# A change to a kernel

A Trainium2 kernel in Tile for eight cores. Each change is traced through the code before it is run; then its result is given, and at the end why.

## The inputs

From the reference program:

~~~python
D_MODEL = 1024
BATCH = 1
SEQ = 256
DEPTH = 1
CHUNK = 64
N_META = 16
EPS = 1e-6
DN_HEADS = 8
DN_HEAD_DIM = 128
DN_QK = DN_HEADS * DN_HEAD_DIM
DN_V = DN_HEADS * DN_HEAD_DIM
CONV_WIDTH = 4
GLA_HEADS = 4
GLA_KEY_DIM = 128
GLA_VAL_DIM = 256
GLA_QK = GLA_HEADS * GLA_KEY_DIM
GLA_V = GLA_HEADS * GLA_VAL_DIM
GLA_RANK = 16
GLA_TAU = 16.0
N_GROUPS = 8
EXPERTS_PER_GROUP = 8
N_EXPERTS = N_GROUPS * EXPERTS_PER_GROUP
TOP_K = 2
D_EXPERT = 512
MOE_BLOCK = 256
IN_SPLITS = (DN_QK, DN_QK, DN_V, DN_V, DN_HEADS, DN_HEADS,
             GLA_QK, GLA_QK, GLA_V, GLA_V, GLA_RANK, D_MODEL, D_MODEL)
D_IN = sum(IN_SPLITS)
kernel_name = 'streaming_hybrid_deltanet_gla_hmoe'
_drawn_inputs = setup_float32
def setup_float32(seed: int = 0) -> dict:
    key = jax.random.key(0)
    ks = jax.random.split(key, 24)
    def nrm(k, shape, scale):
        return jax.random.normal(k, shape, jnp.float32) * scale
    def gain(k, shape):
        return 1.0 + 0.05 * jax.random.normal(k, shape, jnp.float32)
    dt = jnp.exp(jax.random.uniform(ks[5], (DEPTH, DN_HEADS), jnp.float32,
                                    minval=float(np.log(1e-3)), maxval=float(np.log(1e-1))))
    return {
        'x': nrm(ks[0], (BATCH, SEQ, D_MODEL), 1.0),
        'meta_tokens': nrm(ks[1], (N_META, D_MODEL), 1.0),
        'norm_mix': gain(ks[2], (DEPTH, D_MODEL)),
        'w_in': nrm(ks[3], (DEPTH, D_MODEL, D_IN), D_MODEL ** -0.5),
        'conv_dn': nrm(ks[4], (DEPTH, CONV_WIDTH, DN_QK * 2 + DN_V), CONV_WIDTH ** -0.5),
        'a_log': jnp.log(jax.random.uniform(ks[6], (DEPTH, DN_HEADS), jnp.float32, minval=1.0, maxval=16.0)),
        'dt_bias': dt + jnp.log(-jnp.expm1(-dt)),
        'norm_head_dn': gain(ks[7], (DEPTH, DN_HEAD_DIM)),
        'w_proj_dn': nrm(ks[8], (DEPTH, DN_V, D_MODEL), DN_V ** -0.5),
        'w_alpha': nrm(ks[9], (DEPTH, GLA_RANK, GLA_QK), GLA_RANK ** -0.5),
        'b_alpha': nrm(ks[10], (DEPTH, GLA_QK), 0.1),
        'norm_head_gla': gain(ks[11], (DEPTH, GLA_VAL_DIM)),
        'w_proj_gla': nrm(ks[12], (DEPTH, GLA_V, D_MODEL), GLA_V ** -0.5),
        'w_out': nrm(ks[13], (DEPTH, D_MODEL, D_MODEL), D_MODEL ** -0.5),
        'norm_ffn': gain(ks[14], (DEPTH, D_MODEL)),
        'w_group': nrm(ks[15], (DEPTH, D_MODEL, N_GROUPS), D_MODEL ** -0.5),
        'b_group': nrm(ks[16], (DEPTH, N_GROUPS), 0.01),
        'w_router': nrm(ks[17], (DEPTH, D_MODEL, N_EXPERTS), D_MODEL ** -0.5),
        'b_router': nrm(ks[18], (DEPTH, N_EXPERTS), 0.01),
        'w1': nrm(ks[19], (DEPTH, N_EXPERTS, D_MODEL, D_EXPERT), D_MODEL ** -0.5),
        'w3': nrm(ks[20], (DEPTH, N_EXPERTS, D_MODEL, D_EXPERT), D_MODEL ** -0.5),
        'w2': nrm(ks[21], (DEPTH, N_EXPERTS, D_EXPERT, D_MODEL), D_EXPERT ** -0.5),
        'norm_final': gain(ks[22], (D_MODEL,)),
    }
def setup_float32(seed=0):
    import zlib
    import numpy as np
    out = dict(_drawn_inputs(seed))
    spreads = {}
    factors = {'b_group': 5.026, 'b_router': 13.187, 'norm_head_gla': 2.69}
    for name, (base, spread) in spreads.items():
        noise = np.random.default_rng([zlib.crc32(name.encode()), seed]).standard_normal(out[name].shape)
        drawn = base * np.exp(spread * noise) if base else spread * noise
        out[name] = __import__('jax').numpy.asarray(drawn.astype(out[name].dtype))
    for name, factor in factors.items():
        out[name] = (out[name] * factor).astype(out[name].dtype)
    return out
def setup_inputs():
    return {k: jnp.asarray(v).astype(jnp.bfloat16) for k, v in setup_float32(0).items()}
~~~

## The kernel

This version passes the check below. Parts that the changes do not touch are left out, as marked.

~~~python
import numpy as np
from concourse import bass, mybir
F32 = mybir.dt.float32
BF = mybir.dt.bfloat16
HF = mybir.dt.float16
U32 = mybir.dt.uint32
I32 = mybir.dt.int32
AF = mybir.ActivationFunctionType
OP = mybir.AluOpType
AX = mybir.AxisListType
ALLC = ("core_a", "core_b", "hbm")
D = 1024
EPS = 1e-6
CAP = 64
GROUPS = [list(range(8))]
DUMP = None
def input_shard_spec():
    return {
        "a_log": (None, ALLC),
        "dt_bias": (None, ALLC),
        "w_alpha": (None, None, ("core_a", "core_b")),
        "b_alpha": (None, ("core_a", "core_b")),
# ... lines 23 to 33 left out
ARENA_BYTES = 194 * 1024
class Arena:
    def __init__(self, pool, size):
        self.pool, self.holes, self.held = pool, [(0, size)], {}
    def tile(self, shape, dt, name, top=False):
        n = mybir.dt.size(dt)
        for d in shape[1:]:
            n *= d
        n = -(-n // 32) * 32
        holes = list(enumerate(self.holes))
        for i, (o, sz) in holes[::-1] if top else holes:
            if sz >= n:
                if top:
                    self.holes[i:i + 1] = [(o, sz - n)] if sz > n else []
                    o = o + sz - n
                else:
                    self.holes[i:i + 1] = [(o + n, sz - n)] if sz > n else []
                t = self.pool.tile(shape, dt, name=name, offset=o)
                assert name not in self.held, name
                self.held[name] = (o, n)
                return t
        raise ValueError("arena full: %s %d %s" % (name, n, self.holes))
    def free(self, *names):
        for nm in names:
            self.holes.append(self.held.pop(nm))
        self.holes.sort()
        merged = []
        for o, n in self.holes:
            if merged and merged[-1][0] + merged[-1][1] == o:
                merged[-1] = (merged[-1][0], merged[-1][1] + n)
            else:
                merged.append((o, n))
        self.holes = merged
    def room(self, n):
        return any(sz >= n for _, sz in self.holes)
def kernel(tc, ins, outs):
    import contextlib
    nc = tc.nc
    V, S, G, T = nc.vector, nc.scalar, nc.gpsimd, nc.tensor
    out = outs[0]
    sq = nc.sync
    L = 272
    OFF = [0, 16, 144]
    NN = [16, 128, 128]
    es = contextlib.ExitStack()
    with es:
        cp = es.enter_context(tc.tile_pool(name="const", bufs=1))
        mp = Arena(es.enter_context(tc.tile_pool(name="arena", bufs=1)), ARENA_BYTES)
        banks = es.enter_context(contextlib.ExitStack())
        ps = [banks.enter_context(tc.tile_pool(name="ps", bufs=8, space=bass.MemoryType.PSUM))]
        def bank(dt=F32):
            return ps[-1].tile([128, 512 if dt == F32 else 1024], dt, tag="b", name="bk")
        def nosync(inst, *after):
            for a in after:
                tc.add_manual_dep(inst.ins, a.ins.name, mybir.DependencyInfo(mybir.DependencyClass.NoSync, mybir.DependencyReason.DATA), reason="issue order")
            return inst
        S.preload_act_table_set("natural_log_exp_and_others")
        x_t = mp.tile([128, 2, D], BF, name="x_t")
        x_m = mp.tile([16, D], BF, name="x_m")
# ... lines 93 to 95 left out
        S.dma_start(out=x_m[:], in_=ins["meta_tokens"][:, :])
        rwa = cp.tile([8, 128], BF, name="rwa")
        rwc = cp.tile([12, 128], BF, name="rwc")
        S.dma_start(out=rwa[0:8, :], in_=ins["norm_mix"][0, :].rearrange("(k p) -> k p", p=128))
        w_p = mp.tile([128, 8, 256], BF, name="w_p")
        def wproj(q, lo_, nm):
            return q.dma_start(out=w_p[lo_:lo_ + 64], in_=ins[nm][0].rearrange("(h q r) c -> q h (r c)", h=8, r=2))
        wproj(S, 0, "w_proj_dn")
        ci = mp.tile([128, 128], I32, name="ci")
        ri_ = mp.tile([128, 128], I32, name="ri_")
# ... lines 106 to 110 left out
        W = {}
        flight = []
        def paced(dma, nq=2, ahead=4):
            end = flight[-1][1] if flight else 0
            done = [d for d, e_ in flight if e_ <= end - ahead]
            if done:
                tc.add_manual_dep(dma.ins, done[-1].ins.name, mybir.DependencyInfo(mybir.DependencyClass.Sync, mybir.DependencyReason.DATA), reason="pacing")
            flight.append((dma, end + nq))
        def late(inst):
            return tc.keep_in_program_order(inst)
        def wload(name, off, n):
            w = mp.tile([128, 8, n], BF, name="w_" + name)
            paced(sq.dma_start(out=w[:], in_=ins["w_in"][0, :, bass.ds(off, n)].rearrange("(k p) c -> p k c", p=128)))
            W[name] = w
# ... lines 125 to 136 left out
        w_o = mp.tile([128, 8, 128], BF, name="w_o")
        paced(sq.dma_start(out=w_o[:], in_=ins["w_out"][0].rearrange("(p k) c -> p k c", p=128)))
        x_s = mp.tile([128, 2, 128], BF, name="x_s")
        w_ab = mp.tile([128, 8, 2], BF, name="w_ab")
        w_16 = mp.tile([128, 8, 16], BF, name="w_16")
        w_al = cp.tile([16, 128], BF, name="w_al")
        rwb = cp.tile([12, 128], BF, name="rwb")
        row = cp.tile([1, 1042], BF, name="row")
        w_r = cp.tile([128, 72], BF, name="w_r")
        b_r = cp.tile([128, 18], F32, name="b_r")
        g_fin = cp.tile([128, 512], BF, name="g_fin")
        pidc = cp.tile([128, 1], F32, name="pidc")
        ranks = nc.inline_tensor(np.arange(8, dtype=np.float32)[:, None], name="ranks")
        w_lr = mp.tile([128, 8, 16], BF, name="w_lr")
# ... lines 151 to 174 left out
        def stream(limit=96, reserve=0, after=None):
            while todo and limit:
                nm, e, q0 = todo[0]
                if (nm, e) not in we:
                    if not mp.room(8192 + reserve):
                        break
                    we[nm, e] = mp.tile([128, 8, 512] if nm != "w2" else [128, 4, D], BF, name="%s_%d" % (nm, e), top=True)
# ... lines 182 to 196 left out
                if after is not None:
                    tc.add_manual_dep(dma.ins, after.ins.name, mybir.DependencyInfo(mybir.DependencyClass.Sync, mybir.DependencyReason.DATA), reason="behind the exchange")
# ... lines 199 to 202 left out
        ENG = mybir.EngineType
        ms = tc.manual_schedule(engines={ENG.PE, ENG.Activation, ENG.DVE, ENG.Pool})
        ms.__enter__()
        epsc = cp.tile([128, 1], F32, name="epsc")
        V.memset(epsc[:], EPS)
        onesb = cp.tile([128, 128], BF, name="onesb")
        V.memset(onesb[:], 1.0)
        idh = cp.tile([128, 128], HF, name="idh")
        V.tensor_tensor(idh[:], ci[:], ri_[:], OP.is_equal)
        idb = cp.tile([128, 128], BF, name="idb")
        V.tensor_copy(idb[:], idh[:])
        C = {"ui": cp.tile([128, 128], F32, name="f_ui")}
        V.tensor_tensor(C["ui"][:], ci[:], ri_[:], OP.is_ge)
        Cb = {n: cp.tile([128, 128], BF, name="b_" + n) for n in ("ui", "gm")}
# ... lines 217 to 219 left out
        xo = mp.tile([128, 128], I32, name="xo")
        V.tensor_tensor(xo[:], ci[:], ri_[:], OP.bitwise_xor)
        below = mp.tile([128, 128], F32, name="below")
# ... lines 223 to 225 left out
        levT = mp.tile([128, 128], F32, name="levT")
        V.tensor_copy(levT[:], xo[:])
        lm = cp.tile([128, 7, 128], BF, name="lm")
        usb = cp.tile([128, 128], BF, name="usb")
        V.tensor_tensor(usb[:], ci[:], ri_[:], OP.is_gt)
        iof = cp.tile([128, 64], F32, name="iof")
        G.iota(iof[:], [[1, 64]], base=0, channel_multiplier=0, allow_small_or_imprecise_dtypes=True)
        slot = cp.tile([128, 8], F32, name="slot")
        G.iota(slot[0:64, :], [[CAP, 8]], base=0, channel_multiplier=1, allow_small_or_imprecise_dtypes=True)
        G.iota(slot[64:128, :], [[CAP, 8]], base=0, channel_multiplier=1, allow_small_or_imprecise_dtypes=True)
        def exp_(o, i, **kw):
            return S.activation(o, i, AF.Exp, **kw)
        def ln1p_(o, i):
            return S.activation(o, i, AF.Ln, bias=1.0)
        def sigmoid_(o, i):
            exp_(o, i, scale=-1.0)
            ln1p_(o, o)
            exp_(o, o, scale=-1.0)
        def rsqrt_(o, i, scale, n=128):
            S.activation(o, i, AF.Ln, scale=scale, bias=epsc[:n, :])
            return exp_(o, o, scale=-0.5)
        XT = [x_m[:, :], x_t[:, 0, :], x_t[:, 1, :]]
        junk = cp.tile([128, D], BF, name="junk")
        hT = mp.tile([128, 8, L], HF, name="hT")
        xn = mp.tile([128, 3, D], HF, name="xn")
        st = mp.tile([128, 3, 2], F32, name="st")
        jkm = mp.tile([16, D], BF, name="jkm")
        V.scalar_tensor_tensor(jkm[:], XT[0], 1.0, XT[0], OP.mult, OP.mult, accum_out=st[0:16, 0, 0:1])
        for t in (1, 2, 0):
            n = NN[t]
            if t:
                S.activation(junk[:n, :], XT[t], AF.Square, accum_out=st[:n, t, 0:1])
            rsqrt_(st[:n, t, 1:2], st[:n, t, 0:1], 1.0 / D, n)
            V.tensor_scalar(xn[:n, t, :], XT[t], st[:n, t, 1:2], None, OP.mult)
        def warm(n):
            pw0 = bank()
            for _ in range(n):
                T.matmul(pw0[:], onesb[:], onesb[:].unsqueeze(1).to_broadcast([128, 4, 128]), start=True, stop=True)
        warm(10)
        cola = cp.tile([128, 20], F32, name="cola")
# ... lines 266 to 285 left out
        def projT(w, m=128, lo=0):
            p = bank()
            for k in range(8):
                T.matmul(p[0:m, 0:L - lo], w[:, k, 0:m], hT[:, k, lo:L], start=(k == 0), stop=(k == 7))
            return p
        def ft(name, n=L, dt=F32):
            return mp.tile([128, n], dt, name=name)
# ... lines 293 to 300 left out
        CS = {"q": 0, "k": 1, "v": 2}
        def evac0(nm, p):
            S.copy(xc[nm][:, 3:], p[:, 0:L])
        def evac1(nm, p):
            S.activation(y[nm][:], p[:, 0:L], AF.Copy, scale=cwf[:, CS[nm], 3:4])
        def conv(nm):
            for j in range(3):
                V.scalar_tensor_tensor(y[nm][:], xc[nm][:, j:j + L], cwf[:, CS[nm], j:j + 1], y[nm][:], OP.mult, OP.add)
        def sig_steps(o, i):
            return [lambda: exp_(o, i, scale=-1.0), lambda: ln1p_(o, o), lambda: exp_(o, o, scale=-1.0)]
        def ssq(nm):
            p = bank()
            T.matmul(p[:, 0:L], onesb[:], sqq[nm][:], start=True, stop=True)
            return p
        ab = mp.tile([128, 3, 2], F32, name="ab")
        V.memset(ab[:], 0.0)
        gcc = mp.tile([128, 3], F32, name="gcc")
        V.memset(gcc[:], 0.0)
        pz, zst = {}, {}
        szr = mp.tile([128, 2, 2, 128], F32, name="szr")
        zr = mp.tile([128, 2, 256], F32, name="zr")
        def zproj(t):
            pz[t] = bank()
            for j, nm in ((0, "z"), (1, "r")):
                for k in range(8):
                    T.matmul(pz[t][:, j * 128:(j + 1) * 128], hT[:, k, OFF[t + 1]:OFF[t + 1] + 128], W[nm][:, k, :], start=(k == 0), stop=(k == 7))
        def zevac(t):
            S.copy(zr[:, t, :], pz[t][:, 0:256])
            th = ft("thz%d" % t, 256)
            zst[t] = sig_steps(th[:], zr[:, t, :]) + [
                lambda: G.tensor_tensor(szr[:, t].rearrange("p a b -> p (a b)"), th[:], zr[:, t, :], OP.mult)]
# ... lines 332 to 354 left out
        V.tensor_copy(ab[:, 1:3, :], pab[:, 2:6].rearrange("p (t c) -> p t c", t=2))
        S.activation(sqq["k"][:], sil["k"][:], AF.Square)
        evac0("v", pv_)
        evac1("v", pv_)
# ... lines 359 to 361 left out
        xa = mp.tile([128, 3], F32, name="xa")
# ... lines 363 to 370 left out
        onesf = cp.tile([128, 128], F32, name="onesf")
        V.memset(onesf[:], 1.0)
        seg = cp.tile([128, L], F32, name="seg")
# ... lines 374 to 376 left out
        qd2 = mp.tile([128, 2, 2, 128], HF, name="qd2")
        V.memset(qd2[:], 0.0)
        beta = mp.tile([128, 3], F32, name="beta")
        nea = mp.tile([128, 1], F32, name="nea")
        ax_ = mp.tile([128, 3], F32, name="ax_")
        gg = mp.tile([128, 3], F32, name="gg")
# ... lines 383 to 398 left out
        lrT = mp.tile([16, L], HF, name="lrT")
# ... lines 400 to 406 left out
        for t in range(3):
            n = NN[t]
            gb[t] = mp.tile([n, 128], F32, name="gb%d" % t)
            V.tensor_scalar(gb[t][0:n, :], onesf[0:n, :], gg[0:n, t:t + 1], None, OP.mult)
        pgc = bank()
        for t in range(3):
            n = NN[t]
            T.matmul(pgc[0:n, t:t + 1], C["ui"][0:n, 0:n], gg[0:n, t:t + 1], start=True, stop=True)
        pkk = {}
        for t in (1, 2):
            pkk[t] = bank()
            T.matmul(pkk[t][:, 0:128], knT[:, OFF[t]:OFF[t] + 128], knT[:, OFF[t]:OFF[t] + 128], start=True, stop=True)
        pb = bank()
        for t in range(3):
            n = NN[t]
            T.matmul(pb[:, OFF[t]:OFF[t] + n], gb[t][0:n, :], C["ui"][0:n, 0:n], start=True, stop=True)
        V.tensor_tensor(sil["q"][:], y["q"][:], sg["q"][:], OP.mult)
        V.tensor_copy(gcc[0:16, 0:1], pgc[0:16, 0:1])
        V.tensor_copy(gcc[:, 1:3], pgc[:, 1:3])
        ngc = mp.tile([128, 3], F32, name="ngc")
        V.tensor_scalar(ngc[:], gcc[:], -1.0, None, OP.mult)
        S.activation(sqq["q"][:], sil["q"][:], AF.Square)
        gcb = ft("gcb")
        V.tensor_copy(gcb[:], pb[:, 0:L])
        des = {}
        for t in (1, 2, 0):
            n = NN[t]
            de = mp.tile([n, n], F32, name="de%d" % t)
            V.tensor_scalar(de[0:n, 0:n], gcb[0:n, OFF[t]:OFF[t] + n], -1.0, ngc[0:n, t:t + 1], OP.mult, OP.subtract)
            V.tensor_scalar(de[0:n, 0:n], de[0:n, 0:n], 0.0, None, OP.min)
            exp_(de[0:n, 0:n], de[0:n, 0:n])
            des[t] = de
        pss = ssq("q")
        S.activation(ri["q"][:], pss[:, 0:L], AF.Ln, scale=1.0, bias=epsc[:])
        exp_(ri["q"][:], ri["q"][:], scale=-0.5)
        pkk[0] = bank()
        T.matmul(pkk[0][0:16, 0:16], knT[:, 0:16], knT[:, 0:16], start=True, stop=True)
        A = {}
        for t in (1, 2, 0):
            n = NN[t]
            A[t] = mp.tile([n, n], HF, name="A%d" % t)
            V.scalar_tensor_tensor(A[t][0:n, 0:n], pkk[t][0:n, 0:n], beta[0:n, t:t + 1], des[t][0:n, 0:n], OP.mult, OP.mult)
        ams = {}
        def amask(e, t, l0, l1):
            n = NN[t]
            am = mp.tile([n, l1 - l0, n], HF, name="am%d_%d" % (t, l0))
            e.tensor_tensor(am[0:n], A[t][0:n, 0:n].unsqueeze(1).to_broadcast([n, l1 - l0, n]), lm[0:n, l0:l1, 0:n], OP.mult)
            for l in range(l0, l1):
                ams[t, l] = am[0:n, l - l0, :]
        amask(V, 1, 0, 1)
        amask(V, 2, 0, 1)
        amask(V, 0, 0, 4)
        amask(G, 1, 1, 2)
        amask(G, 2, 1, 2)
        for l in range(2, 7):
            amask(G, 1, l, l + 1)
            amask(G, 2, l, l + 1)
        tp = bank(BF)
        T.transpose(tp[:, 0:12], rwb[:], idb[0:12, 0:12])
        colb = cp.tile([128, 12], F32, name="colb")
        V.tensor_copy(colb[:], tp[:, 0:12])
        tp = bank(BF)
        for r in range(2):
            for h in range(2):
                T.transpose(tp[h * 64:(h + 1) * 64, r * 12:(r + 1) * 12], rwb[:, r:128:2], idb[0:12, 0:12])
        colh = cp.tile([128, 2], F32, name="colh")
        for h in range(2):
            V.tensor_copy(colh[h * 64:(h + 1) * 64, :], tp[h * 64:(h + 1) * 64, 0:24].rearrange("p (r c) -> p r c", r=2)[:, :, 8 + h])
        DC = {}
        def level_a(lv):
            st_ = {"lv": lv, "ts": [t for t in (1, 2, 0) if 1 << lv < NN[t]], "nd": {}, "p": {}}
            for t in st_["ts"]:
                n = NN[t]
                st_["nd"][t] = mp.tile([n, 2, n], HF, name="D%d_%d" % (t, lv))
                st_["p"][t] = bank(HF if lv == 0 else F32)
                if lv == 0:
                    T.transpose(st_["p"][t][0:n, 0:n], ams[t, 0], idh[0:n, 0:n])
                else:
                    T.matmul(st_["p"][t][0:n, 0:n], ams[t, lv], DC[t][0:n, 0, :], start=True, stop=True)
            return st_
        def level_b(st_):
            lv = st_["lv"]
            st_["Q"] = {}
            for t in st_["ts"]:
                n = NN[t]
                if lv == 0:
                    V.tensor_tensor(st_["nd"][t][0:n, 1, :], idb[0:n, 0:n], ams[t, 0], OP.subtract)
                else:
                    q = mp.tile([n, n], HF, name="Q%d_%d" % (t, lv))
                    S.copy(q[0:n, 0:n], st_["p"][t][0:n, 0:n])
                    st_["Q"][t] = q
        def level_c(st_):
            lv = st_["lv"]
            for t in st_["ts"]:
                n = NN[t]
                nd = st_["nd"][t]
                if lv == 0:
                    V.tensor_tensor(nd[0:n, 0, :], idb[0:n, 0:n], st_["p"][t][0:n, 0:n], OP.subtract)
                else:
                    dc, q = DC[t], st_["Q"][t]
                    p1 = bank()
                    T.matmul(p1[0:n, 0:n], dc[0:n, 1, :], q[0:n, 0:n], start=True, stop=True)
                    if 2 << lv >= n:
                        V.tensor_tensor(nd[0:n, 0, :], dc[0:n, 0, :], p1[0:n, 0:n], OP.subtract)
                    else:
                        T.matmul(p1[0:n, n:2 * n], q[0:n, 0:n], dc[0:n, 1, :], start=True, stop=True)
                        V.tensor_tensor(nd[0:n], dc[0:n], p1[0:n, 0:2 * n].rearrange("p (a b) -> p a b", a=2), OP.subtract)
            DC.update(st_["nd"])
        class Gather:
            def __init__(self, **dst):
                self.dst = {n: d if type(d) is tuple else (d, n) for n, d in dst.items()}
                own = [n for n, (_, lead) in self.dst.items() if lead == n]
                self.es = contextlib.ExitStack()
                self.cc = self.es.enter_context(tc.collective(replica_groups=GROUPS, shared_outs=[d for d, _ in self.dst.values()], sems=len(own)))
                self.sem = dict(zip(own, self.cc.sems))
            def send(self, *parts):
                total = {}
                for n, src, *how in parts:
                    how = how[0] if how else {"repeat": "R p f -> S p R f"}
                    d, lead = self.dst[n]
                    inc = self.cc.remote_dma_broadcast_einops(d, src, remote_sem=self.sem[lead], **how)
                    got = total.setdefault(lead, [0, []])
                    got[0] += inc
                    got[1].append(d)
                for lead, (inc, ds) in total.items():
                    self.cc.wait_inc(self.sem[lead], inc, acquire=ds)
        DEAL = {"rearrange": "R p S f -> S p R f"}
        lv = level_a(0)
        level_b(lv)
        zproj(0)
        level_c(lv)
        qnT = ft("qnT", L, HF)
        V.scalar_tensor_tensor(qnT[:], sil["q"][:], 128.0 ** -0.5, ri["q"][:], OP.mult, OP.mult)
        conv("v")
        mp.free(*[a + b for a in ("xc", "y", "sg", "sil", "sqq", "ri", "w_") for b in "kq"], "w_v", "x_t", "x_m", "xn", "ci", "ri_", "xo", "below", "levT", "gb0", "gb1", "gb2", "de0", "de1", "de2")
        G1 = mp.tile([128, 8, 512], HF, name="G1")
        G2 = mp.tile([128, 8, 256], HF, name="G2")
        G3 = mp.tile([128, 8, 138], F32, name="G3")
        GE = mp.tile([128, 8, 16], HF, name="GE")
        GY = mp.tile([128, 4, 8, 64], HF, name="GY")
        S4 = mp.tile([128, 4, 8, 4], BF, name="S4")
        OB = mp.tile([128, 2, 2, 8, 64], BF, name="OB")
        pla = bank()
        T.matmul(pla[:, 0:L], w_al[:], lrT[:], start=True, stop=True)
        la, lab, bb = ft("la"), ft("lab"), ft("bb")
        zevac(0)
        zst[0][0]()
        lv = level_a(1)
        S.activation(lab[:], pla[:, 0:L], AF.Abs, bias=colb[:, 10:11])
        level_b(lv)
        V.tensor_scalar(la[:], pla[:, 0:L], colb[:, 10:11], None, OP.add)
        zproj(1)
        exp_(lab[:], lab[:], scale=-1.0)
        level_c(lv)
        ln1p_(lab[:], lab[:])
        a1, a2, a3 = sig_steps(sg["v"][:], y["v"][:])
        zst[0][1]()
        lv = level_a(2)
        level_b(lv)
        zevac(1)
        zst[1][0]()
        a1()
        V.scalar_tensor_tensor(la[:], la[:], 0.0, lab[:], OP.min, OP.subtract)
        pgm = bank()
        for k in range(8):
            T.matmul(pgm[0:16, 0:256], hT[:, k, 0:16], W["gv"][:, k, :], start=(k == 0), stop=(k == 7))
        level_c(lv)
        V.tensor_tensor_scan(bb[:], seg[:], la[:], 0.0, OP.mult, OP.add)
        a2()
        pgv = {}
        lv = level_a(3)
        level_b(lv)
        zst[0][2]()
        zst[0][3]()
        a3()
        b4 = bb[:, 16:L].rearrange("p (c j) -> p c j", j=64)
        dm = mp.tile([128, 4, 64], F32, name="dm")
        G.tensor_tensor(dm[:], b4, b4[:, :, 31:32].to_broadcast([128, 4, 64]), OP.subtract)
        dl = ft("dl")
        V.tensor_scalar(dl[:, 0:16], bb[:, 0:16], bb[:, 15:16], None, OP.subtract)
        V.tensor_tensor(dl[:, 16:L].rearrange("p (c j) -> p c j", j=64), b4, b4[:, :, 63:64].to_broadcast([128, 4, 64]), OP.subtract)
        pgv[0] = bank()
        for k in range(8):
            T.matmul(pgv[0][:, 0:256], hT[:, k, OFF[1]:OFF[1] + 128], W["gv"][:, k, :], start=(k == 0), stop=(k == 7))
        level_c(lv)
        eq, ek, eb, ekd = ft("eq", 256), ft("ek", 256), ft("eb", 256), ft("ekd")
        gvm = mp.tile([16, 256], HF, name="gvm")
        gv = mp.tile([128, 2, 256], HF, name="gv")
        V.tensor_copy(gvm[:], pgm[0:16, 0:256])
        V.tensor_tensor(sil["v"][:], y["v"][:], sg["v"][:], OP.mult)
        vT = sil["v"]
        zst[1][1]()
        lv = level_a(4)
        exp_(ekd[:], dl[:], scale=-1.0 / 16)
        level_b(lv)
        exp_(eb[:], bb[:, 16:L], scale=1.0 / 16)
        pgv[1] = bank()
        for k in range(8):
            T.matmul(pgv[1][:, 0:256], hT[:, k, OFF[2]:OFF[2] + 128], W["gv"][:, k, :], start=(k == 0), stop=(k == 7))
        level_c(lv)
        kdT = ft("kdT", L, HF)
        V.tensor_tensor(kdT[:], pk[:, 0:L], ekd[:], OP.mult)
        S.copy(gv[:, 0, :], pgv[0][:, 0:256])
        dmf = dm[:].rearrange("p c j -> p (c j)")
        sc = 128.0 ** -0.5
        tpn = {}
        for t in range(3):
            n = NN[t]
            tpn[t] = bank(HF)
            T.transpose(tpn[t][0:n, 0:128], knT[:, OFF[t]:OFF[t] + n], idh[:])
            T.transpose(tpn[t][0:n, 128:256], vT[:, OFF[t]:OFF[t] + n], idh[:])
        Eb = ft("Eb")
        egc = mp.tile([128, 3], F32, name="egc")
        bec = mp.tile([128, 3], F32, name="bec")
        eld = mp.tile([128, 3], F32, name="eld")
        exp_(egc[:], gcc[:])
        V.tensor_tensor(bec[:], egc[:], beta[:], OP.mult)
        for t in range(3):
            n = NN[t]
            exp_(eld[0:n, t:t + 1], gcc[0:n, t:t + 1], scale=-1.0, bias=gcb[0:n, OFF[t] + n - 1:OFF[t] + n])
        kb_tok, kd_tok, vb = {}, {}, {}
        for t in range(3):
            for d, nm in ((kb_tok, "kbt"), (kd_tok, "kdt"), (vb, "vb")):
                d[t] = mp.tile([128, 128], HF, name="%s%d" % (nm, t))
        def dn_ops(t, e):
            n = NN[t]
            if e is S:
                S.activation(kb_tok[t][0:n, :], tpn[t][0:n, 0:128], AF.Copy, scale=bec[0:n, t:t + 1])
                S.activation(kd_tok[t][0:n, :], tpn[t][0:n, 0:128], AF.Copy, scale=eld[0:n, t:t + 1])
                S.activation(vb[t][0:n, :], tpn[t][0:n, 128:256], AF.Copy, scale=beta[0:n, t:t + 1])
            else:
                V.tensor_scalar(kb_tok[t][0:n, :], tpn[t][0:n, 0:128], bec[0:n, t:t + 1], None, OP.mult)
                V.tensor_scalar(kd_tok[t][0:n, :], tpn[t][0:n, 0:128], eld[0:n, t:t + 1], None, OP.mult)
                V.tensor_scalar(vb[t][0:n, :], tpn[t][0:n, 128:256], beta[0:n, t:t + 1], None, OP.mult)
        lv = level_a(5)
        level_b(lv)
        dn_ops(0, S)
        dn_ops(1, S)
        zst[1][2]()
        zst[1][3]()
        tp = bank(HF)
        T.transpose(tp[0:16, 0:128], kdT[:, 0:16], idh[:])
        T.transpose(tp[:, 128:256], kdT[:, 16:144], idh[:])
        T.transpose(tp[:, 256:384], kdT[:, 144:272], idh[:])
        level_c(lv)
        kd_m = mp.tile([16, 128], HF, name="kd_m")
        V.tensor_copy(kd_m[:], tp[0:16, 0:128])
        kd = mp.tile([128, 2, 128], HF, name="kd")
        V.tensor_copy(kd[:].rearrange("p t c -> p (t c)"), tp[:, 128:384])
        pqk = {}
        QKT = {}
        dT = {}
        lv = level_a(6)
        level_b(lv)
        exp_(Eb[:], gcb[:])
        S.copy(gv[:, 1, :], pgv[1][:, 0:256])
        for t in (1, 2):
            pqk[t] = bank()
            T.matmul(pqk[t][:, 0:128], knT[:, OFF[t]:OFF[t] + 128], qnT[:, OFF[t]:OFF[t] + 128], start=True, stop=True)
        level_c(lv)
        Dtb = {t: DC[t][0:NN[t], 0, :] for t in range(3)}
        dn_ops(2, V)
        for t in (1, 2):
            dT[t] = ft("dT%d" % t, 128)
            V.tensor_scalar(dT[t][:], gcb[:, OFF[t]:OFF[t] + 128], gcc[:, t:t + 1], 0.0, OP.subtract, OP.min)
            exp_(dT[t][:], dT[t][:])
            G.tensor_tensor(dT[t][:], dT[t][:], Cb["ui"], OP.mult)
        qdT = ft("qdT", L, HF)
        G.tensor_tensor(qdT[:], qnT[:], Eb[:], OP.mult)
        G.memset(OB[:], 0.0)
        ag = Gather(o=G1[:], m=G2[:], h=G3[:], e=GE[:], y0=GY[:, 0], s0=S4[:, 0],
                    y1=GY[:, 1, :, 0:32], y2=GY[:, 2, :, 0:32], y3=GY[:, 3], z1=(GY[:, 1, :, 32:64], "y1"), z2=(GY[:, 2, :, 32:64], "y2"), **{"s%d" % b: (S4[:, b], "y%d" % b) for b in range(1, 4)},
                    **{"f%d%d" % (t, h): OB[:, t, h] for t in range(2) for h in range(2)})
        exp_(eq[:], dmf, scale=1.0 / 16)
        exp_(ek[:], dmf, scale=-1.0 / 16)
        mp.free("la", "lab", "yv", "sgv", "xcv", "dl", "thz0", "thz1", "zr", "w_gv", "w_gq", "w_gk", "w_z", "w_r", "lrT")
        sb, sf = {}, {}
        for c in range(4):
            sf[c], sb[c] = ft("sf%d" % c, 256), ft("sfb%d" % c, 256, BF)
        nwT = {}
        pw = {}
# ... lines 688 to 731 left out
        def headnorm(nm, p, n, dt_):
            s2 = mp.tile([128, 2], F32, name="s2" + nm)
            S.activation(junk[:, 0:n], p[:, 0:n], AF.Square, accum_out=s2[:, 0:1])
            rsqrt_(s2[:, 1:2], s2[:, 0:1], 1.0 / n)
            return s2
# ... lines 737 to 770 left out
        oT = mp.tile([128, 2, 256], HF, name="oT")
# ... lines 772 to 795 left out
        ms.__exit__(None, None, None)
        keep = ("oT", "G1", "G2", "G3", "GE", "GY", "S4", "OB", "siggd", "siggg", "w_p", "w_o", "x_s")
        mp.free(*[n for n in mp.held if n not in keep and n[:3] not in ("w1_", "w2_", "w3_")])
        tp = bank(BF)
        xsT = mp.tile([128, 256], F32, name="xsT")
# ... lines 801 to 803 left out
        gw = cp.tile([128, 72], F32, name="gw")
        V.tensor_scalar(gw[:], w_r[:], colb[:, 11:12], None, OP.mult)
        def keep_warm(n, gate=None):
            pw_ = bank()
            prev = None
            if gate is not None:
                prev = T.matmul(pw_[:, 0:8], onesb[:], gate, start=True, stop=True)
            for _ in range(n):
                m = T.matmul(pw_[:], onesb[:], lm[:, 0:4, :], start=True, stop=True)
                if prev is not None:
                    nosync(m, prev)
                prev = m
        ag.send(("o", oT[:].rearrange("p a b -> p (a b)")))
        stream(7, after=o_last)
        keep_warm(10)
# ... lines 819 to 826 left out
        m1 = mp.tile([128, 256], F32, name="m1")
        V.tensor_tensor(m1[:], pd[:, 0:256], sig["gd"][:], OP.mult)
        m2 = mp.tile([128, 256], F32, name="m2")
        V.tensor_tensor(m2[:], pg[:, 0:256], sig["gg"][:], OP.mult)
        mg = mp.tile([128, 256], HF, name="mg")
        mg_i = V.tensor_tensor(mg[:], m1[:], m2[:], OP.add)
        mp.free("G1", "oT", "siggd", "siggg", "m1", "m2", "w_p")
        ag.send(("m", mg[:], {"repeat": "R (a k) f -> S (R a) k f", "sizes": {"k": 8}}))
        stream(7, after=mg_i)
        pay = mp.tile([128, 138], F32, name="pay")
        payh = pay[:, 0:136].bitcast(HF)
        pe = mp.tile([128, 8, 16], HF, name="pe")
        hsT = mp.tile([128, 256], F32, name="hsT")
# ... lines 840 to 858 left out
        for t in range(2):
            S.activation(junk[:, 0:128], payh[:, t * 128:(t + 1) * 128], AF.Square, accum_out=pay[:, 136 + t:137 + t])
        prt3 = prt[:, 0:144].rearrange("p (t c) -> p t c", t=2)
        pay_i = V.tensor_copy(payh[:, 256:272].rearrange("p (t c) -> p t c", t=2), prt3[:, :, 0:8])
# ... lines 863 to 866 left out
        ps.append(es.enter_context(tc.tile_pool(name="ps2", bufs=6, space=bass.MemoryType.PSUM)))
        psy = es.enter_context(tc.tile_pool(name="psy", bufs=1, space=bass.MemoryType.PSUM))
        keep_warm(6)
        ag.send(("h", pay[:]), ("e", pe[:], DEAL))
        gate = [pay_i]
        stream(reserve=24576, after=gate.pop())
        h2 = G3[:, :, 0:128].bitcast(HF).rearrange("p r (t c) -> p r t c", t=2)
        def st2(name, shape=(), dt=F32):
            return mp.tile([128, 2] + list(shape), dt, name=name)
        def per8(a):
            return a.unsqueeze(2).to_broadcast([128, 2, 8])
        def iof8(n=8):
            return iof[:, 0:n].unsqueeze(1).to_broadcast([128, 2, n])
# ... lines 880 to 916 left out
        cnt = mp.tile([128, 1], F32, name="cnt")
        cnti = mp.tile([128, 1], I32, name="cnti")
        jk8, gsum, gw_ = mp.tile([128, 8], F32, name="jk8"), st2("gsum"), st2("gw_")
# ... lines 920 to 924 left out
        def gates_a():
            for t in range(2):
                V.scalar_tensor_tensor(ei[:, t, :], ple3[:, t, :], rs[:, t:t + 1], b_r[:, 8:16], OP.mult, OP.add)
            for t in range(2):
                V.max(mx2[:, t, :], ei[:, t, :])
            V.tensor_tensor(dv[:], mx2[:, :, 1], mx2[:, :, 0], OP.subtract)
            for t in range(2):
                exp_(jk8[:], lo[:, t, 0:8], bias=nm_[:, t:t + 1], accum_out=gsum[:, t:t + 1])
            rexp.append(exp_(dv[:], dv[:]))
        def gates_b():
# ... lines 935 to 942 left out
            V.tensor_tensor(gt[:], iof8(), per8(ti[:, :, 0]), OP.is_equal)
            V.tensor_tensor(gt2[:], iof8(), per8(ti[:, :, 1]), OP.is_equal)
            V.tensor_tensor(gt[:], gt[:], per8(g12[:, :, 0]), OP.mult)
            V.tensor_tensor(gt2[:], gt2[:], per8(g12[:, :, 1]), OP.mult)
            V.tensor_tensor(gth[:], gt[:], gt2[:], OP.add)
            V.tensor_reduce(cnt[:], p2[:, 0:8], AX.X, OP.max)
            V.tensor_scalar(cnti[:], cnt[:], CAP + 0.5, None, OP.is_gt)
        ob = mp.tile([128, 2, 2, 64], BF, name="ob")
        RES = 9216
        flag = []
        ALL5 = (ENG.PE, ENG.Activation, ENG.DVE, ENG.Pool, ENG.SP)
        def moe(b):
            before = set(mp.held)
            X = "_b%d" % b
            def mt(shape, dt, name):
                return mp.tile(shape, dt, name=name + X)
            if b:
                sb_ = mt([128, 2], F32, "slb")
                V.tensor_scalar(sb_[:], sl[:], -float(b * CAP), None, OP.add)
            else:
                sb_ = sl
            selr = mt([128, 2, CAP], HF, "selr")
            sel = mt([128, 2, CAP], BF, "sel")
            for t in range(2):
                V.tensor_scalar(selr[:, t, :], iof[:], sb_[:, t:t + 1], mr[:, t:t + 1], OP.is_equal, OP.mult)
            for t in range(2):
                G.tensor_scalar(sel[:, t, :], iof[:], sb_[:, t:t + 1], mine[:, t:t + 1], OP.is_equal, OP.mult)
            Y = [psy.tile([128, 512], F32, tag="Y%d" % c, name="Y%d" % c) for c in range(2)]
            xg = mt([128, 8, CAP], HF, "xg")
            px = {}
            for h in range(2):
                px[h] = bank()
                for k in range(4):
                    for t in range(2):
                        T.matmul(px[h][:, k * CAP:(k + 1) * CAP], h2[:, h * 4 + k, t, :], selr[:, t, :], start=(t == 0), stop=(t == 1))
            for t in range(2):
                for c in range(2):
                    for h in range(2):
                        T.matmul(Y[c][h * 64:(h + 1) * 64, 0:256], sel[:, t, :], h2[:, h * 4 + 2 * c:h * 4 + 2 * c + 2, t, :], start=(t == 0), stop=False)
            if b == 0:
                keep_warm(1)
            V.tensor_tensor(xg[:, 0:4, :], px[0][:, 0:256].rearrange("p (k s) -> p k s", k=4),
                            colb[:, 0:4].unsqueeze(2).to_broadcast([128, 4, CAP]), OP.mult)
            for k in range(4, 8):
                S.activation(xg[:, k, :], px[1][:, (k - 4) * CAP:(k - 3) * CAP], AF.Copy, scale=colb[:, k:k + 1])
            if b == 0:
                gates_a()
                gates_b()
            if b == 0:
                stream(reserve=RES, after=gate.pop() if gate else None)
            v1 = mt([128, 2], F32, "v1")
            v2 = mt([128, 2], F32, "v2")
            pos = mt([128, 2], F32, "pos")
            posb = mt([128, 2, 128], HF, "posb")
            pT = mt([128, 256], F32, "pT")
            us = mt([128, 8, 256], BF, "us")
            gsl = mt([64, 8], F32, "gsl")
            late(S.preload_act_table_set("silu_and_others"))
            ph, hid, hT_ = {}, {}, {}
            def load(e):
                if b == 0:
                    return
                for nm in ("w1", "w3", "w2"):
                    w = mp.tile([128, 8, 512] if nm != "w2" else [128, 4, D], BF, name="%s_%d%s" % (nm, e, X), top=True)
                    sq.dma_start(out=w[:], in_=ins[nm][0, e].rearrange("(k p) f -> p k f", p=128))
                    we[nm, e] = w
            def up(e, ks, lo_=0, hi=512):
                for k in ks:
                    for a, nm in ((0, "w1"), (1, "w3")):
                        T.matmul(ph[e][a * 64:(a + 1) * 64, lo_:hi], xg[:, k, :], we[nm, e][:, k, lo_:hi], start=(k == 0), stop=(k == 7))
            def act(e, lo_=0, hi=512):
                n = hi - lo_
                si = mt([64, n], F32, "si%d_%d" % (e, lo_))
                S.activation(si[:], ph[e][0:64, lo_:hi], AF.Silu)
                hid[e, lo_] = mt([64, n], BF, "hid%d_%d" % (e, lo_))
                V.scalar_tensor_tensor(hid[e, lo_][:], si[:], gsl[:, e:e + 1], ph[e][64:128, lo_:hi], OP.mult, OP.mult)
            def turn(e, lo_=0, hi=512):
                n = (hi - lo_) // 128
                pt = bank(BF)
                for f in range(n):
                    T.transpose(pt[:, f * 64:(f + 1) * 64], hid[e, lo_][:, f * 128:(f + 1) * 128], idb[0:64, 0:64])
                h_ = mt([128, n, CAP], BF, "hidT%d_%d" % (e, lo_))
                V.tensor_copy(h_[:].rearrange("p f s -> p (f s)"), pt[:, 0:n * 64])
                for f in range(n):
                    hT_[e, lo_ // 128 + f] = h_[:, f, :]
                mp.free("si%d_%d%s" % (e, lo_, X), "hid%d_%d%s" % (e, lo_, X))
            def down_part(e, f, c):
                for h in range(2):
                    T.matmul(Y[c][h * 64:(h + 1) * 64, 0:256], hT_[e, f], we["w2", e][:, f, h * 512 + c * 256:h * 512 + (c + 1) * 256],
                             start=False, stop=(e == 7 and f == 3))
            def down(e):
                for f in range(4):
                    for c in range(2):
                        down_part(e, f, c)
                sfx = "" if b == 0 else X
                mp.free("w1_%d%s" % (e, sfx), "w3_%d%s" % (e, sfx), "w2_%d%s" % (e, sfx))
                mp.free(*[n for n in mp.held if n.startswith("hidT%d_" % e)])
                if b == 0:
                    stream(reserve=RES, after=gate.pop() if gate else None)
            load(0)
            for e in range(8):
                if b == 0 and e == 3:
                    flag.append(nc.values_load(cnti[0:1, 0:1], min_val=0, max_val=1))
                if b == 0 and e == 6:
                    tc.switch_hint(dict.fromkeys(ALL5, flag[0]), 2, label="more")
                if e < 7:
                    load(e + 1)
                ph[e] = bank()
                up(e, range(0, 6))
                if e:
                    turn(e - 1)
                up(e, range(6, 8))
                if e == 0:
                    pg_ = bank()
                    for t in range(2):
                        T.matmul(pg_[0:64, 0:8], sel[:, t, :], gth[:, t, :], start=(t == 0), stop=(t == 1))
                    V.tensor_copy(gsl[:], pg_[0:64, 0:8])
                act(e)
                if e:
                    down(e - 1)
                else:
                    V.tensor_scalar(v1[:], sb_[:], 0.0, None, OP.is_ge)
                    V.tensor_scalar(v2[:], sb_[:], float(CAP), None, OP.is_lt)
                    V.tensor_tensor(v1[:], v1[:], v2[:], OP.mult)
                    V.scalar_tensor_tensor(pos[:], gi[:], float(CAP), sb_[:], OP.mult, OP.add)
                    V.scalar_tensor_tensor(pos[:], pos[:], 1.0, v1[:], OP.add, OP.mult)
                    V.tensor_scalar(pos[:], pos[:], -1.0, None, OP.add)
                    for t in range(2):
                        V.tensor_scalar(posb[:, t, :], onesf[:], pos[:, t:t + 1], None, OP.mult)
                if e == 1:
                    pp = bank()
                    for t in range(2):
                        T.matmul(pp[:, t * 128:(t + 1) * 128], posb[:, t, :], idh[:], start=True, stop=True)
                    V.tensor_copy(pT[:], pp[:, 0:256])
                if 2 <= e <= 5:
                    for r in (2 * e - 4, 2 * e - 3):
                        V.tensor_scalar(us[:, r, :], pT[:], slot[:, r:r + 1], None, OP.is_equal)
            late(S.preload_act_table_set("natural_log_exp_and_others"))
            turn(7)
            fo = mt([128, 8, 64], HF, "fo")
            sy = mt([128, 2], F32, "sy")
            syh = mt([128, 4], BF, "syh")
            for c in range(2):
                for f in range(4):
                    down_part(7, f, c)
                S.activation(junk[:, 0:256], Y[c][:, 0:256], AF.Square, accum_out=sy[:, c:c + 1])
                G.tensor_copy(syh[:, 2 * c:2 * c + 1], sy[:, c:c + 1])
                G.tensor_tensor(syh[:, 2 * c + 1:2 * c + 2], sy[:, c:c + 1], syh[:, 2 * c:2 * c + 1], OP.subtract)
                V.tensor_tensor(fo[:, 4 * c:4 * c + 4, :].rearrange("p r c -> p (r c)"), Y[c][:, 0:256], g_fin[:, c * 256:(c + 1) * 256], OP.mult)
            sfx = "" if b == 0 else X
            mp.free("w1_7" + sfx, "w3_7" + sfx, "w2_7" + sfx)
            mp.free(*[n for n in mp.held if n.startswith("hidT7_")])
            if b in (1, 2):
                ag.send(("s%d" % b, syh[:]), ("y%d" % b, fo[:, :, 0:32], DEAL), ("z%d" % b, fo[:, :, 32:64], DEAL))
            else:
                ag.send(("s%d" % b, syh[:]), ("y%d" % b, fo[:], DEAL))
            return us
        def finish(b, us, X):
            def mt(shape, dt, name):
                return mp.tile(shape, dt, name=name + X)
            po = {}
            sst = mt([128, 2], F32, "sst")
            rst = mt([128, 2], F32, "rst")
            pr = bank()
            for t in range(2):
                for r in range(8):
                    T.matmul(pr[:, 4 * t:4 * t + 4], us[:, r, t * 128:(t + 1) * 128], S4[:, b, r, :], start=(r == 0), stop=(r == 7))
            V.tensor_reduce(sst[:], pr[:, 0:8].rearrange("p (t c) -> p t c", t=2), AX.X, OP.add)
            rsqrt_(rst[:], sst[:], 1.0 / D)
            for h in range(2):
                po[h] = bank()
            for t in range(2):
                for r in range(8):
                    for h in range(2):
                        T.matmul(po[h][:, t * 64:(t + 1) * 64], us[h * 64:(h + 1) * 64, r, t * 128:(t + 1) * 128], GY[h * 64:(h + 1) * 64, b, r, :],
                                 start=(r == 0), stop=(r == 7))
            for t in range(2):
                for h in range(2):
                    o, p_ = ob[:, t, h, :], po[h][:, t * 64:(t + 1) * 64]
                    if b:
                        V.scalar_tensor_tensor(o, p_, rst[:, t:t + 1], o, OP.mult, OP.add)
                    elif h:
                        S.activation(o, p_, AF.Copy, scale=rst[:, t:t + 1])
                    else:
                        V.tensor_scalar(o, p_, rst[:, t:t + 1], None, OP.mult)
        def collect():
            ag.send(*[("f%d%d" % (t, h), ob[:, t, h, :]) for t in range(2) for h in range(2)])
        def store():
            for t in range(2):
                for h in range(2):
                    sq.dma_start(out=out[0, t * 128:(t + 1) * 128, h * 512:(h + 1) * 512], in_=OB[:, t, h].rearrange("p r c -> p (r c)"))
        def mark():
            return list(mp.holes), dict(mp.held)
        def reset(m):
            mp.holes, mp.held = list(m[0]), dict(m[1])
        us0 = moe(0)
        keep_warm(4)
        ms.__exit__(None, None, None)
        m1 = mark()
        for arm in tc.Switch(dict.fromkeys(ALL5, flag[0]), 2, hint="more"):
            reset(m1)
            G.remote_dma_hostgen_rebase(issue_order_token=ag.cc.token)
            with tc.manual_schedule(engines={ENG.PE, ENG.Activation, ENG.DVE}):
                finish(0, us0, "_f%d" % arm)
                m2 = mark()
                for b in range(1, 4) if arm else ():
                    reset(m2)
                    finish(b, moe(b), "_g%d" % b)
                collect()
        store()
        ag.es.close()
~~~

## The check

Each version is built for the chip and then run in the instruction-level simulator with its race detector on. The run must end, and the outputs must be finite and agree with the reference within bounds. A version can fail by a data race, a semaphore race, a deadlock, NaN or inf, wrong values, a read of memory that it has not written, or a refusal by the build. The simulator fills memory that was never written with NaN and refuses most reads of bytes that still belong to an earlier tile. Tile gives a tile its slot at its first write; tiles of one tag take their slots in the order in which the code first writes them, while other ready work may be reordered; a deadlock over slots is found when the kernel is built. The race detector takes semaphore waits and drains, with what follows from them, as order. Queue order serves between TensorE's matmuls and transposes, except in the row-tile case below; on another engine it does not order a compute instruction's write after an earlier compute instruction's read, whatever the distance. It also counts as data races, when nothing orders them, two engines on one PSUM bank and 32-partition quadrant, reads included; two matmuls from different row tiles of one tiling mode into one bank and quadrant; and two Pool instructions in which different Q7 cores both read or both write the same 16 partitions, the cores being counted from each operand's start partition. A wait on an engine's compute instruction covers its earlier compute instructions. Most reads of SBUF or PSUM bytes last written under another tensor's name are refused, padding included.

## Change 1, to the kernel above

~~~diff
--- before.py
+++ after.py
@@ -544,7 +544,7 @@
         G3 = mp.tile([128, 8, 138], F32, name="G3")
         GE = mp.tile([128, 8, 16], HF, name="GE")
         GY = mp.tile([128, 4, 8, 64], HF, name="GY")
-        S4 = mp.tile([128, 4, 8, 4], BF, name="S4")
+        S4 = mp.tile([128, 4, 8, 8], BF, name="S4")
         OB = mp.tile([128, 2, 2, 8, 64], BF, name="OB")
         pla = bank()
         T.matmul(pla[:, 0:L], w_al[:], lrT[:], start=True, stop=True)
@@ -1080,22 +1080,21 @@
             late(S.preload_act_table_set("natural_log_exp_and_others"))
             turn(7)
             fo = mt([128, 8, 64], HF, "fo")
-            sy = mt([128, 2], F32, "sy")
-            syh = mt([128, 4], BF, "syh")
+            syh = mt([128, 2, 4], BF, "syh")
+            sy = syh[:].rearrange("p c x -> p (c x)").bitcast(F32).rearrange("p (c x) -> p c x", c=2)[:, :, 0]
             for c in range(2):
                 for f in range(4):
                     down_part(7, f, c)
                 S.activation(junk[:, 0:256], Y[c][:, 0:256], AF.Square, accum_out=sy[:, c:c + 1])
-                G.tensor_copy(syh[:, 2 * c:2 * c + 1], sy[:, c:c + 1])
-                G.tensor_tensor(syh[:, 2 * c + 1:2 * c + 2], sy[:, c:c + 1], syh[:, 2 * c:2 * c + 1], OP.subtract)
+                G.tensor_tensor(syh[:, c, 2:3], sy[:, c:c + 1], syh[:, c, 1:2], OP.subtract)
                 V.tensor_tensor(fo[:, 4 * c:4 * c + 4, :].rearrange("p r c -> p (r c)"), Y[c][:, 0:256], g_fin[:, c * 256:(c + 1) * 256], OP.mult)
             sfx = "" if b == 0 else X
             mp.free("w1_7" + sfx, "w3_7" + sfx, "w2_7" + sfx)
             mp.free(*[n for n in mp.held if n.startswith("hidT7_")])
             if b in (1, 2):
-                ag.send(("s%d" % b, syh[:]), ("y%d" % b, fo[:, :, 0:32], DEAL), ("z%d" % b, fo[:, :, 32:64], DEAL))
+                ag.send(("s%d" % b, syh[:].rearrange("p c x -> p (c x)")), ("y%d" % b, fo[:, :, 0:32], DEAL), ("z%d" % b, fo[:, :, 32:64], DEAL))
             else:
-                ag.send(("s%d" % b, syh[:]), ("y%d" % b, fo[:], DEAL))
+                ag.send(("s%d" % b, syh[:].rearrange("p c x -> p (c x)")), ("y%d" % b, fo[:], DEAL))
             return us
         def finish(b, us, X):
             def mt(shape, dt, name):
@@ -1106,7 +1105,7 @@
             pr = bank()
             for t in range(2):
                 for r in range(8):
-                    T.matmul(pr[:, 4 * t:4 * t + 4], us[:, r, t * 128:(t + 1) * 128], S4[:, b, r, :], start=(r == 0), stop=(r == 7))
+                    T.matmul(pr[:, 4 * t:4 * t + 4], us[:, r, t * 128:(t + 1) * 128], S4[:, b, r, :].rearrange("p (c x) -> p c x", c=2)[:, :, 1:3], start=(r == 0), stop=(r == 7))
             V.tensor_reduce(sst[:], pr[:, 0:8].rearrange("p (t c) -> p t c", t=2), AX.X, OP.add)
             rsqrt_(rst[:], sst[:], 1.0 / D)
             for h in range(2):
~~~

### Trace

1. Hunks in the diff's order.
- Hunk 1: `S4` goes from `[128, 4, 8, 4]` to `[128, 4, 8, 8]` BF, so 256 to 512 bytes per partition; its block and rank strides double.
- Hunk 2a: the fp32 tile `sy` disappears. `syh` becomes `[128, 2, 4]` BF, 16 bytes per partition, and `sy` becomes an fp32 view into it.
- Hunk 2b: `G.tensor_copy` into `syh` is removed; the subtraction reads `syh[:, c, 1:2]` and writes `syh[:, c, 2:3]`.
- Hunk 2c: both `ag.send` calls send all eight BF elements of `syh`.
- Hunk 3: the `pr` matmul takes columns 1 and 2 of each group of four from `S4`.

2. Layout of the view. `syh[:].rearrange("p c x -> p (c x)")` is `[128, 8]` BF, 16 bytes. `.bitcast(F32)` gives `[128, 4]`; `rearrange("p (c x) -> p c x", c=2)` gives `[128, 2, 2]`; `[:, :, 0]` gives `[128, 2]` with step 2 fp32. So `sy[:, 0:1]` covers bytes 0 to 3 and `sy[:, 1:2]` covers bytes 8 to 11. In BF elements these are `syh[:, 0, 0:2]` and `syh[:, 1, 0:2]`. The arena offset is a multiple of 32, so the fp32 starts at 0 and 8 are aligned to 4. A bitcast on a sliced tile also occurs in `pay[:, 0:136].bitcast(HF)`, so the form exists.

3. Does the removed copy leave the value wrong? In little-endian order element 0 of a group is the low half of the fp32 and element 1 the high half. `syh[:, c, 1]` therefore is the fp32 truncated to bf16. The subtraction `sy - syh[:, c, 1]` is the remaining mantissa, at most about 2^-7 of the value, rounded to bf16 in element 2. High plus rest gives about 16 bits of mantissa, as good as the old pair. The sum of squares is non-negative and finite, so the truncation is benign, and the arithmetic closes.

4. Is there a data race on the overlaid bytes? For c=0 ScalarE writes bytes 0 to 3 through `accum_out=sy[:, c:c + 1]`. GpSimd then reads bytes 0 to 3 and 2 to 3 and writes bytes 4 to 5. For c=1 ScalarE writes bytes 8 to 11, GpSimd reads 8 to 11 and 10 to 11, and writes 12 to 13. All are accesses to one tile, so Tile orders the read after the write. The c=1 write touches none of the c=0 bytes. Between the two Pool instructions, outputs are disjoint and each Q7 core handles its own 16 partitions from the same start partition. The removed copy was also the producer of `syh[:, 2c]` for the next Pool instruction; now that producer is ScalarE, with a tracked edge. No race is found here.

5. Operand legality. GpSimd takes fp32 and bf16 inputs in SBUF with a bf16 output, all element aligned (bytes 2, 4, 10, 12 for bf16). ScalarE still reads `Y[c]` in PSUM and writes its accumulator to SBUF. Nothing here puts PSUM on GpSimd.

6. Space. The `S4` growth is 256 bytes and `sy` frees 32 bytes; the growth is small and the total cannot be formed because allocations are left out. `reset(m)` restores the same lists, and nothing frees `sy` by name, so no name lookup fails.

7. Shapes of the send. `s0=S4[:, 0]` is `[128, 8, 8]`, and the source is `[128, 8]`; the pattern `"R p f -> S p R f"` has f=8 on both sides. For b=0, 16 bytes per rank go to `S4[:, 0, r, :]`, bytes 16r to 16r+15. For b=1 and 2 the lead is `y1` or `y2` as before, and for b=3 `y3`. The increments returned by `remote_dma_broadcast_einops` are summed per lead as before, so no semaphore count is hard-coded.

8. Consumer. `S4[:, b, r, :]` rearranged to `[128, 2, 4]` and cut to `[:, :, 1:3]` is `[128, 2, 2]`, four moving columns against `pr[:, 4t:4t+4]`. A multi-dimensional moving operand against a flat output already occurs in `warm`. With r=0, middle 4 and last 7, the columns are elements 1, 2, 5, 6 of each rank. `V.tensor_reduce` over four columns adds high0, rest0, high1, rest1. So elements 0, 3, 4 and 7 never reach arithmetic.

9. Who writes every byte that the send reads? Per group of four, elements 0 and 1 come from the activation's accumulator and element 2 from `G.tensor_tensor`. Element 3 is bytes 6 to 7 in group 0 and bytes 14 to 15 in group 1. Which line writes `syh[:, c, 3]`? The sequence for c=0 writes bytes 0 to 5; the sequence for c=1 writes bytes 8 to 13. No memset of `syh` exists, and no other line names it before the send. Yet `("s%d" % b, syh[:].rearrange("p c x -> p (c x)"))` makes the remote DMA read all 16 bytes on all 128 partitions.

10. Could those four bytes count as written? `syh` is a fresh arena tile made by `mt([128, 2, 4], BF, "syh")`. The arena is one reused region: before the MoE, `mp.free(*[n for n in mp.held if n not in keep ...])` returns part of it, and first-fit hands the holes out again. Bytes 6 to 7 and 14 to 15 therefore hold either data written under another tile's name or the NaN fill. The check refuses most reads of bytes last written under another tensor's name, padding included, and counts a read of memory the version has not written as a fault. That the matmul later skips element 3 does not help, because the source read happens in the DMA.

11. Is this conditional? The send for b=0 sits at the end of `moe(0)`, which runs outside the Switch on every core, so it is met whichever arm is taken. The old code wrote all four elements of `syh` (0 and 1 for c=0, 2 and 3 for c=1), so the old send read only written bytes. The fault arrived with the pad element.

12. Weighing. Values, race order, shapes and operand rules hold in steps 3 to 8. The fault found is the send of the two unwritten pad elements, certain on every schedule and first met at `ag.send(("s0", ...))`. If the bytes were NaN, they would land in `S4` elements that the matmul skips, so an output NaN is less likely than a refused read. The forecast is a refusal of the read of unwritten or stale bytes.

Verdict before the run: it reads memory that it has not written, or goes out of bounds (chance of passing: 5 in 100).

### Result

The version read memory that it had not written, or went out of bounds.

~~~text
concourse.bass_interp.WorkerFailure: Worker process crashed during simulation: 1 (exit code 1), 2 (exit code 1), 3 (exit code 1), 4 (exit code 1), 5 (exit code 1), 6 (exit code 1), 7 (exit code 1), 8 (exit code 1)
Worker 1 raised RuntimeError: Attempt to read data for sbuf tensor syh_b0_1799 (id: 317) accessed memory that's potentially conflicting with
- G2_613 (line 51, id: 130)
(The other workers' errors are in this exception's `raised`, and on stderr.)
~~~

## Trying a fix

Step 9 found it. The message's reader, `syh_b0_1799` (id 317), is the source of the b=0 send; the four pad bytes `syh[:, :, 3]` still belong to an earlier tile, `G2_613` (id 130). A write covering the pads before every send cures it.

~~~diff
--- before.py
+++ after.py
@@ -545,5 +545,5 @@
         GE = mp.tile([128, 8, 16], HF, name="GE")
         GY = mp.tile([128, 4, 8, 64], HF, name="GY")
-        S4 = mp.tile([128, 4, 8, 8], BF, name="S4")
+        S4 = mp.tile([128, 4, 8, 4], F32, name="S4")
         OB = mp.tile([128, 2, 2, 8, 64], BF, name="OB")
         pla = bank()
@@ -1082,5 +1082,7 @@
             fo = mt([128, 8, 64], HF, "fo")
             syh = mt([128, 2, 4], BF, "syh")
-            sy = syh[:].rearrange("p c x -> p (c x)").bitcast(F32).rearrange("p (c x) -> p c x", c=2)[:, :, 0]
+            syw = syh[:].rearrange("p c x -> p (c x)").bitcast(F32)
+            sy = syw.rearrange("p (c x) -> p c x", c=2)[:, :, 0]
+            V.memset(syh[:], 0.0)
             for c in range(2):
                 for f in range(4):
@@ -1093,7 +1095,7 @@
             mp.free(*[n for n in mp.held if n.startswith("hidT7_")])
             if b in (1, 2):
-                ag.send(("s%d" % b, syh[:].rearrange("p c x -> p (c x)")), ("y%d" % b, fo[:, :, 0:32], DEAL), ("z%d" % b, fo[:, :, 32:64], DEAL))
+                ag.send(("s%d" % b, syw), ("y%d" % b, fo[:, :, 0:32], DEAL), ("z%d" % b, fo[:, :, 32:64], DEAL))
             else:
-                ag.send(("s%d" % b, syh[:].rearrange("p c x -> p (c x)")), ("y%d" % b, fo[:], DEAL))
+                ag.send(("s%d" % b, syw), ("y%d" % b, fo[:], DEAL))
             return us
         def finish(b, us, X):
@@ -1106,5 +1108,5 @@
             for t in range(2):
                 for r in range(8):
-                    T.matmul(pr[:, 4 * t:4 * t + 4], us[:, r, t * 128:(t + 1) * 128], S4[:, b, r, :].rearrange("p (c x) -> p c x", c=2)[:, :, 1:3], start=(r == 0), stop=(r == 7))
+                    T.matmul(pr[:, 4 * t:4 * t + 4], us[:, r, t * 128:(t + 1) * 128], S4[:, b, r, :].bitcast(BF).rearrange("p (c x) -> p c x", c=2)[:, :, 1:3], start=(r == 0), stop=(r == 7))
             V.tensor_reduce(sst[:], pr[:, 0:8].rearrange("p (t c) -> p t c", t=2), AX.X, OP.add)
             rsqrt_(rst[:], sst[:], 1.0 / D)
~~~

The memset owns all 16 bytes of `syh` before ScalarE and GpSimd write them, and Tile orders those overlapping writes. A low half read as bf16 can look like NaN, so the send now carries finite fp32 words, as `pay` does. `S4` keeps 512 bytes per partition, and both sides stay four words wide. The remaining risk is the `bitcast` on the received slice or a fault the stopped run hid; both look small. Chance of passing: 85 in 100.

The patched version passed the check.

The run confirms that the refused read is gone and that the fp32 send and `bitcast` build and run (not run on a chip). The patch cures the fault: all 16 bytes of `syh` have a writer. The whole-tile memset also makes the activation and subtraction writes wait; By the code a memset of `syh[:, :, 3:4]` alone would have given the pads their writer (not run). The matmul reads no pad, so the zeros serve the rule on reads and not the values. The fp32 transport was not tested alone, so its need is unproven. The printed lines show no other place to mend.

## Why change 1 failed

The deciding rule is the check's own: most reads of bytes last written under another tensor's name are refused, padding included, whatever the receiver later skips. The old kernel was protected because its two Pool instructions per `c` wrote all four columns of the `[128, 4]` tile.

On a chip the stale bytes would travel into `S4` elements 3 and 7, which `[:, :, 1:3]` skips, so by the code the result would be unaffected; only the checker objects (not run on a chip).

The trace in hindsight. Step 9 decided it. Step 10 left two possibilities open, another tile's data or the NaN fill; the message settles this for another tile's bytes. Step 10 relied on the arena's reuse of freed holes without forming the offset, and the named `G2` bears out the reuse, though the `mp.free` that the step quotes keeps `G2`, so a line left out likely released it. Step 12's expectation of a refused read before any output NaN holds. The trace named no second fault, and the patched version showed none.

To carry over. When a packed tile gains pad elements and a send or any other read covers them, list the writer of every byte under that tile's name, even of bytes the receiver's matmul skips.
